# A change to a kernel

A Trainium2 kernel in Tile. Each change is traced through the code before it is run; then its result is given, and at the end why.

## The inputs

From the reference program:

~~~python
D_MODEL = 2048
BATCH = 1
SEQ = 256
DEPTH = 1
MEM_LEN = 256
D_FF = 5632
CONV_CH = 1536
CONV_WIDTH = 31
MLA_HEADS = 12
Q_LORA = 512
KV_LORA = 512
QK_NOPE = 128
QK_ROPE = 64
QK_DIM = QK_NOPE + QK_ROPE
V_HEAD = 128
MEM_HEADS = 4
MEM_HEAD_DIM = 256
N_BRANCH = 3
ROPE_THETA = 10000.0
EPS = 1e-6
Q_BLOCK = 128
IN_SIZES = (2 * CONV_CH, Q_LORA, KV_LORA, QK_ROPE, MEM_HEADS * MEM_HEAD_DIM, N_BRANCH * D_MODEL)
IN_COLS = 2 * CONV_CH + Q_LORA + KV_LORA + QK_ROPE + MEM_HEADS * MEM_HEAD_DIM + N_BRANCH * D_MODEL
kernel_name = "hybrid_gated_conformer_mla_memory_layer"
_first_inputs = setup_inputs
~~~

The reference program's inputs, by name, type and shape:

~~~text
x: float32 [1, 256, 2048]
mem: float32 [1, 256, 2048]
positions: int32 [1, 256]
g_ffn1: float32 [1, 2048]
w_ffn1_gu: float32 [1, 2048, 11264]
w_ffn1_down: float32 [1, 5632, 2048]
g_mix: float32 [1, 2048]
w_in: float32 [1, 2048, 11328]
b_gate: float32 [1, 6144]
conv_w: float32 [1, 31, 1536]
conv_b: float32 [1, 1536]
conv_ln_g: float32 [1, 1536]
conv_ln_b: float32 [1, 1536]
w_conv_out: float32 [1, 1536, 2048]
g_q_a: float32 [1, 512]
w_uq: float32 [1, 512, 2304]
g_kv_a: float32 [1, 512]
w_ukv: float32 [1, 512, 3072]
g_qnorm: float32 [1, 192]
g_knorm: float32 [1, 192]
w_mla_out: float32 [1, 1536, 2048]
g_mem: float32 [1, 2048]
w_mem_kv: float32 [1, 2048, 2048]
g_mqnorm: float32 [1, 256]
g_mknorm: float32 [1, 256]
w_mem_out: float32 [1, 1024, 2048]
w_out: float32 [1, 2048, 2048]
g_ffn2: float32 [1, 2048]
w_ffn2_gu: float32 [1, 2048, 11264]
w_ffn2_down: float32 [1, 5632, 2048]
~~~

## The kernel

This version passes the check below. Parts that the changes do not touch are left out, as marked.

~~~python
import heapq
import math
from contextlib import ExitStack
import numpy as np
import concourse.bass as bass
import concourse.tile as tile
from concourse import mybir
from concourse._compat import with_exitstack
from concourse.masks import make_identity
F32 = mybir.dt.float32
F32R = mybir.dt.float32r
I32 = mybir.dt.int32
AF = mybir.ActivationFunctionType
ALU = mybir.AluOpType
AX = mybir.AxisListType
P = 128
D = 2048
S = 256
D_FF = 5632
CONV_CH = 1536
CONV_W = 31
HEADS = 12
QK_NOPE = 128
QK_ROPE = 64
QK_DIM = 192
MEM_HEADS = 4
MEM_HD = 256
LORA = 512
EPS = 1e-6
ROPE_THETA = 10000.0
CB = 512
NCB = D // CB
PAD = CONV_W - 1
IN_CONV = 0
IN_CQ = 2 * CONV_CH
IN_CKV = IN_CQ + LORA
IN_KPE = IN_CKV + LORA
IN_MQ = IN_KPE + QK_ROPE
IN_GATE = IN_MQ + MEM_HEADS * MEM_HD
MASKED = -1.0e30
MAGIC = float(1.5 * 2.0 ** 23)
NB_RAW = 4
NB_H = 5
NB_L = 5
NB_GEN = 32
def split_const(value, widths):
    parts, rest = [], value
    for w in widths:
        e = math.floor(math.log2(abs(rest)))
        q = 2.0 ** (e - w + 1)
        part = math.floor(rest / q) * q
        parts.append(float(part))
        rest -= part
    parts.append(float(np.float32(rest)))
    return parts
def inv_freqs():
    return (ROPE_THETA ** (-np.arange(0, QK_ROPE, 2) / QK_ROPE)).astype(np.float32)
class Layer:
    def __init__(self, ctx, tc, d, out):
        self.tc, self.nc, self.d, self.out = tc, tc.nc, d, out
        pool = lambda **kw: ctx.enter_context(tc.tile_pool(**kw))
        self.cst = pool(name="cst", bufs=1)
        self.wp = pool(name="wp", bufs=1)
        self.gp = pool(name="gp", bufs=NB_GEN)
        self.sp = pool(name="sp", bufs=2)
        self.dp = pool(name="dp", bufs=1, space=bass.MemoryType.DRAM)
        self.accp = pool(name="accp", bufs=4, space=bass.MemoryType.PSUM)
        self.mp = pool(name="mp", bufs=4, space=bass.MemoryType.PSUM)
        self.n = 0
        self.clock = 0.0
        self.due = []
        self.pin = True
    def nm(self, s):
        self.n += 1
        return f"{s}_{self.n}"
    def gen(self, shape, dt=F32, name="g"):
        return self.gp.tile([P] + list(shape), dt, tag="gen", name=self.nm(name))
    def const(self, shape, dt=F32, name="c"):
        n = self.nm(name)
        return self.cst.tile(shape, dt, tag=n, name=n)
    def small(self, shape, name="st"):
        return self.sp.tile([P] + list(shape), F32, tag="small", bufs=24, name=self.nm(name))
    def acc(self):
        return self.accp.tile([P, CB], F32, tag="acc", name=self.nm("acc"))
    def misc(self):
        return self.mp.tile([P, CB], F32, tag="misc", name=self.nm("misc"))
    def junk(self):
        return self.sp.tile([P, CB], F32, tag="junk", bufs=2, name=self.nm("junk"))
    def defer(self, chunks, fn):
        self.n += 1
        heapq.heappush(self.due, (self.clock + chunks, self.n, fn))
    def tick(self, chunks):
        self.clock += chunks
        while self.due and self.due[0][0] <= self.clock:
            heapq.heappop(self.due)[2]()
    def until(self, ready):
        while not ready():
            heapq.heappop(self.due)[2]()
    def flush(self):
        self.until(lambda: not self.due)
    def pinned(self, ins, pin=False):
        return self.tc.keep_in_program_order(ins) if pin or self.pin else ins
    def chunk(self, W, k0, kk, c0, N):
        nc = self.nc
        raw = self.wp.tile([P, kk, N], F32, tag="raw", bufs=NB_RAW, name=self.nm("raw"))
        nc.sync.dma_start(out=raw, in_=W[k0 * P:(k0 + kk) * P, c0:c0 + N].rearrange("(k p) c -> p k c", p=P))
        wh = self.wp.tile([P, kk, N], F32R, tag="wh", bufs=NB_H, name=self.nm("wh"))
        self.pinned(nc.scalar.copy(wh, raw))
        wl = self.wp.tile([P, kk, N], F32R, tag="wl", bufs=NB_L, name=self.nm("wl"))
        self.pinned(nc.vector.tensor_tensor(out=wl, in0=raw, in1=wh.bitcast(F32), op=ALU.subtract))
        return wh, wl
    def linear(self, W, c0, N, xT, nk, before=None):
        nc = self.nc
        ps = [self.acc()[:, :N] for _ in range(2)]
        step = max(2, 1024 // N)
        k0s = list(range(0, nk, step))
        if before is not None:
            k0s.insert(1, 1)
        for k0, k1 in zip(k0s, k0s[1:] + [nk]):
            if before is not None:
                before(k0)
            kk = k1 - k0
            wh, wl = self.chunk(W, k0, kk, c0, N)
            for j in range(kk):
                kt = k0 + j
                xh, xl = xT(kt)
                st, sp = kt == 0, kt == nk - 1
                for tt in range(2):
                    t = slice(tt * P, tt * P + P)
                    nc.tensor.matmul(ps[tt], xh[:, t], wh[:, j, :], start=st, stop=False)
                    nc.tensor.matmul(ps[tt], xl[:, t], wh[:, j, :], start=False, stop=False)
                    nc.tensor.matmul(ps[tt], xh[:, t], wl[:, j, :], start=False, stop=sp)
            self.tick(kk * N / 1024.0)
        return ps
    def rsqrt_mean(self, ss, n, dim, out=None):
        gp = self.nc.gpsimd
        v = self.small([n], "v")
        gp.tensor_scalar(out=v, in0=ss, scalar1=1.0 / dim, scalar2=EPS, op0=ALU.mult, op1=ALU.add)
        r = self.small([n], "r") if out is None else out
        gp.tensor_tensor(out=r, in0=v, in1=self.mhalf[:, :n], op=ALU.pow)
        return r
    def sumsq(self, acc_ap, src, scale=1.0, pin=False):
        j = self.junk()
        shp = src.shape
        n = 1
        for s in shp[1:]:
            n *= s
        self.pinned(self.nc.scalar.activation(out=j[:, :n], in_=src, func=AF.Square, scale=scale,
                                              accum_out=acc_ap), pin)
    def split_from(self, h, l, src, scale=None):
        nc = self.nc
        if scale is None:
            nc.scalar.copy(h, src)
            nc.vector.tensor_tensor(out=l, in0=src, in1=h.bitcast(F32), op=ALU.subtract)
        else:
            nc.scalar.activation(out=h, in_=src, func=AF.Identity, scale=scale)
            nc.vector.scalar_tensor_tensor(out=l, in0=src, scalar=scale, in1=h.bitcast(F32),
                                           op0=ALU.mult, op1=ALU.subtract)
    def block_T(self, src, gain, delay=0.0, step=0.0):
        nc = self.nc
        t = {"left": 2}
        def piece(j0):
            if j0 == 0:
                t["h"] = self.gen([4, S], F32R, "tH")
                t["l"] = self.gen([4, S], F32R, "tL")
            h, l = t["h"], t["l"]
            ps = self.misc().rearrange("p (j t) -> p j t", j=2)
            for j in range(2):
                for tt in range(2):
                    nc.tensor.transpose(ps[:, j, tt * P:(tt + 1) * P],
                                        src[:, tt, (j0 + j) * P:(j0 + j + 1) * P], self.ident)
            g0 = gain(j0)
            if g0 is None or isinstance(g0, float):
                self.split_from(h[:, j0:j0 + 2, :], l[:, j0:j0 + 2, :], ps, g0)
            else:
                for j in range(2):
                    self.split_from(h[:, j0 + j, :], l[:, j0 + j, :], ps[:, j, :], gain(j0 + j))
            t["left"] -= 1
        for i in range(2):
            if delay + i * step > 0:
                self.defer(delay + i * step, lambda i=i: piece(2 * i))
            else:
                piece(2 * i)
        return t
    def xT_fn(self, blocks):
        def get(kt):
            t = blocks[kt // 4]
            self.until(lambda: t["left"] < 2 - kt % 4 // 2)
            return t["h"][:, kt % 4, :], t["l"][:, kt % 4, :]
        return get
    def stats(self, xs, dim, delay, step=1.0, pin=False, t=None):
        t = {} if t is None else t
        ss = self.small([2, len(xs)], "ss")
        def one(c):
            for tt in range(2):
                self.sumsq(ss[:, tt, c:c + 1], xs[c][:, tt], pin=pin)
        def last():
            t["r"] = self.finish_stats(ss, dim)
        for c in range(len(xs)):
            self.defer(delay + step * c, lambda c=c: one(c))
        self.defer(delay + step * len(xs), last)
        return t
    def get(self, t, key="r"):
        self.until(lambda: key in t)
        return t[key]
    def setup(self):
        nc, d = self.nc, self.d
        self.ident = self.const([P, P], name="ident")
        make_identity(nc, self.ident)
        self.mhalf = self.const([P, 16], name="mhalf")
        nc.gpsimd.memset(self.mhalf, -0.5)
    def load_gains(self, rows, name, eng):
        nc = self.nc
        total = sum(r.shape[0] // P for r in rows)
        st = self.junk()
        o, spans = 0, []
        for r in rows:
            n = r.shape[0] // P
            eng.dma_start(out=st[o:o + n, :P], in_=r.rearrange("(n p) -> n p", p=P))
            spans.append((o, n))
            o += n
        ps = self.misc()
        self.pinned(nc.tensor.transpose(ps[:, :total], st[:total, :P], self.ident[:total, :total]), name == "gains")
        cols = self.const([P, total], name=name)
        nc.scalar.copy(cols, ps[:, :total])
        return [cols[:, a:a + n] for a, n in spans]
    def setup_mixer(self):
        nc, d = self.nc, self.d
        (self.g_mix, self.g_ffn2, self.g_mem, self.ln_g, self.ln_b, self.cv_b, self.g_q_a, self.g_kv_a,
         gqn, gkn, gmq, gmk) = self.load_gains(
            [d["g_mix"], d["g_ffn2"], d["g_mem"], d["conv_ln_g"], d["conv_ln_b"], d["conv_b"], d["g_q_a"],
             d["g_kv_a"], d["g_qnorm"][0:P], d["g_knorm"][0:P], d["g_mqnorm"], d["g_mknorm"]], "gains", nc.gpsimd)
        self.g_nope = self.const([P, 1], name="g_nope")
        nc.vector.tensor_tensor(out=self.g_nope, in0=gqn, in1=gkn, op=ALU.mult)
        self.g_mm = self.const([P, 2], name="g_mm")
        nc.vector.tensor_tensor(out=self.g_mm, in0=gmq, in1=gmk, op=ALU.mult)
        self.cw = self.const([P, 12, CONV_W], name="cw")
        for b in range(3):
            st = self.junk()
            nc.gpsimd.dma_start(out=st[:CONV_W, :], in_=d["conv_w"][:, b * CB:(b + 1) * CB])
            ps = self.misc()
            for j in range(4):
                self.pinned(nc.tensor.transpose(ps[:, j * CONV_W:(j + 1) * CONV_W], st[:CONV_W, j * P:(j + 1) * P],
                                                self.ident[:CONV_W, :CONV_W]), True)
            nc.vector.tensor_copy(self.cw[:, 4 * b:4 * b + 4, :].rearrange("p a b -> p (a b)"),
                                  ps[:, :4 * CONV_W])
        self.mask = self.const([P, S], name="mask")
        nc.gpsimd.memset(self.mask, 0.0)
        nc.gpsimd.affine_select(out=self.mask, in_=self.mask, compare_op=ALU.is_ge, fill=MASKED, base=P,
                                pattern=[[-1, S]], channel_multiplier=1)
        self.ones = self.const([P, P], name="ones")
        nc.gpsimd.memset(self.ones, 1.0)
        self.eps = self.const([P, 1], name="eps")
        nc.gpsimd.memset(self.eps, EPS)
        self.rope_tables()
    def rope_tables(self):
# ... lines 257 to 267 left out
        W = self.gen([16, 2, H2], F32, "rope")
# ... lines 269 to 272 left out
        TWO_PI = 2.0 * math.pi
        BIG = 4096.0 * TWO_PI
        def nearest(out, src, per):
            v.tensor_scalar(out=fl(out), in0=fl(src), scalar1=1.0 / per, scalar2=MAGIC, op0=ALU.mult, op1=ALU.add)
            v.tensor_scalar(out=fl(out), in0=fl(out), scalar1=MAGIC, scalar2=None, op0=ALU.subtract)
        def sub(acc, n, c):
            v.scalar_tensor_tensor(out=fl(acc), in0=fl(n), scalar=-c, in1=fl(acc), op0=ALU.mult, op1=ALU.add)
        p = split_const(BIG, [7, 7, 7, 7])
# ... lines 281 to 296 left out
        LIM = 3.1415925
        v.tensor_scalar(out=fl(a), in0=fl(a), scalar1=LIM, scalar2=-LIM, op0=ALU.min, op1=ALU.max)
        sn, cs, hs = W[:, 5], W[:, 6], W[:, 7]
        nc.scalar.activation(out=fl(sn), in_=fl(a), func=AF.Sin)
        nc.scalar.activation(out=fl(hs), in_=fl(a), func=AF.Sin, scale=0.5)
        v.tensor_tensor(out=fl(cs), in0=fl(hs), in1=fl(hs), op=ALU.mult)
        v.tensor_scalar(out=fl(cs), in0=fl(cs), scalar1=-2.0, scalar2=1.0, op0=ALU.mult, op1=ALU.add)
        self.rope = {}
        for nmq in ("g_qnorm", "g_knorm"):
            g = self.const([P, QK_ROPE], name="gr")
            nc.gpsimd.dma_start(out=g, in_=d[nmq][P:QK_DIM].partition_broadcast(P))
            C = self.const([P, 2, QK_ROPE], name="ropeC")
            Sn = self.const([P, 2, QK_ROPE], name="ropeS")
            for half in range(2):
                hs_ = slice(half * H2, (half + 1) * H2)
                ho_ = slice((1 - half) * H2, (2 - half) * H2)
                v.tensor_tensor(out=C[:, :, hs_], in0=cs, in1=g[:, hs_].unsqueeze(1).to_broadcast([P, 2, H2]),
                                op=ALU.mult)
                v.tensor_tensor(out=Sn[:, :, hs_], in0=sn, in1=g[:, ho_].unsqueeze(1).to_broadcast([P, 2, H2]),
                                op=ALU.mult)
            v.tensor_scalar(out=Sn[:, :, 0:H2], in0=Sn[:, :, 0:H2], scalar1=-1.0, scalar2=None, op0=ALU.mult)
            self.rope[nmq] = (C, Sn)
    def gate_up(self, W, xT, rstd_, before=None, between=None):
        nc = self.nc
        hT = []
        for b in range(D_FF // CB):
            pg = self.linear(W, b * CB, CB, xT, D // P, before if b == 0 else None)
            rstd = self.get(rstd_)
            if b == 1 and between is not None:
                between()
            sg = self.gen([2, CB], F32, "sg")
            for tt in range(2):
                nc.scalar.activation(out=sg[:, tt], in_=pg[tt], func=AF.Silu, scale=rstd[:, tt:tt + 1])
            pu = self.linear(W, D_FF + b * CB, CB, xT, D // P)
            h = self.gen([2, CB], F32, "h")
            for tt in range(2):
                nc.vector.scalar_tensor_tensor(out=h[:, tt], in0=pu[tt], scalar=rstd[:, tt:tt + 1], in1=sg[:, tt],
                                               op0=ALU.mult, op1=ALU.mult)
            hT.append(self.block_T(h, lambda j: None, 1.5, 1.0))
        return hT
    def finish_stats(self, ss, dim):
        s2 = self.small([2], "s2")
        self.nc.vector.tensor_reduce(out=s2, in_=ss, axis=AX.X, op=ALU.add)
        return self.rsqrt_mean(s2, 2, dim)
    def gains(self, name, c):
        g = getattr(self, name)
        return lambda j: g[:, 4 * c + j:4 * c + j + 1]
    def run(self):
        nc, d = self.nc, self.d
        self.setup()
        x_v = d["x"].rearrange("(t p) c -> p t c", p=P)
        out_v = self.out.rearrange("(t p) c -> p t c", p=P)
        xs, blocks = [], []
        rstd = {}
        def load_x(k0):
            if k0 == 0:
                (self.g_ffn1,) = self.load_gains([d["g_ffn1"]], "g1", nc.scalar)
            c = k0 // 2
            if c < NCB and k0 % 2 == 0:
                x = self.gen([2, CB], F32, "x")
                n = CB // 2 if c == 0 else CB
                for o in range(0, CB, n):
                    nc.sync.dma_start(out=x[:, :, o:o + n], in_=x_v[:, :, c * CB + o:c * CB + o + n])
                xs.append(x)
            if k0 in (0, 2, 6, 10):
                c = (k0 + 2) // 4
                blocks.append(self.block_T(xs[c], self.gains("g_ffn1", c), 0.0, 0.1))
            self.pin = k0 < 2
            if k0 == 14:
                self.stats(xs, D, 0.1, 0.1, True, rstd)
        hT = self.gate_up(d["w_ffn1_gu"], self.xT_fn(blocks), rstd, load_x, self.setup_mixer)
        xd = [self.dp.tile([P, 2, CB], F32, tag=f"xd{c}", name=f"xd{c}") for c in range(NCB)]
        blocks = []
        for c in range(NCB):
            ps = self.linear(d["w_ffn1_down"], c * CB, CB, self.xT_fn(hT), D_FF // P)
            for tt in range(2):
                nc.vector.scalar_tensor_tensor(out=xs[c][:, tt], in0=ps[tt], scalar=0.5, in1=xs[c][:, tt],
                                               op0=ALU.mult, op1=ALU.add)
            nc.gpsimd.dma_start(out=xd[c], in_=xs[c])
            blocks.append(self.block_T(xs[c], self.gains("g_mix", c), 1.0, 1.0))
        rstd = self.stats(xs, D, 2.5, 1.0)
        merged = self.mixer(self.xT_fn(blocks), rstd)
        mT = merged
        xs, blocks = [], []
        for c in range(NCB):
            x = self.gen([2, CB], F32, "x1")
            nc.gpsimd.dma_start(out=x, in_=xd[c])
            xs.append(x)
        for c in range(NCB):
            ps = self.linear(d["w_out"], c * CB, CB, self.xT_fn(mT), D // P)
            for tt in range(2):
                nc.vector.tensor_tensor(out=xs[c][:, tt], in0=ps[tt], in1=xs[c][:, tt], op=ALU.add)
            blocks.append(self.block_T(xs[c], self.gains("g_ffn2", c), 1.0, 1.0))
        rstd = self.stats(xs, D, 2.5, 1.0)
        hT = self.gate_up(d["w_ffn2_gu"], self.xT_fn(blocks), rstd)
        for c in range(NCB):
            ps = self.linear(d["w_ffn2_down"], c * CB, CB, self.xT_fn(hT), D_FF // P)
            for tt in range(2):
                nc.vector.scalar_tensor_tensor(out=xs[c][:, tt], in0=ps[tt], scalar=0.5, in1=xs[c][:, tt],
                                               op0=ALU.mult, op1=ALU.add)
                nc.scalar.dma_start(out=out_v[:, tt, c * CB:(c + 1) * CB], in_=xs[c][:, tt])
    def mixer(self, xT, rstd_):
        nc, d = self.nc, self.d
        W = d["w_in"]
        KT = D // P
        aT = [self.gen([3, PAD + S], F32, "aT") for _ in range(4)]
        ys = [self.gen([4, S], F32, "y") for _ in range(3)]
        for a in aT:
            nc.gpsimd.memset(a[:, :, 0:PAD], 0.0)
        for b in range(3):
            p2 = self.linear(W, CONV_CH + b * CB, CB, xT, KT)
            if b == 0:
                r0 = self.get(rstd_)
                self.rmix = rstd = self.const([P, 2], name="rmix")
                nc.vector.tensor_copy(rstd, r0)
            sg = self.gen([2, CB], F32, "csg")
            for tt in range(2):
                nc.scalar.activation(out=sg[:, tt], in_=p2[tt], func=AF.Sigmoid, scale=rstd[:, tt:tt + 1])
            p1 = self.linear(W, b * CB, CB, xT, KT)
            a = self.gen([2, CB], F32, "ca")
            for tt in range(2):
                nc.vector.scalar_tensor_tensor(out=a[:, tt], in0=p1[tt], scalar=rstd[:, tt:tt + 1], in1=sg[:, tt],
                                               op0=ALU.mult, op1=ALU.mult)
            def piece(j0, a, b):
                ps = self.misc().rearrange("p (j t) -> p j t", j=2)
                for j in range(2):
                    for tt in range(2):
                        nc.tensor.transpose(ps[:, j, tt * P:(tt + 1) * P],
                                            a[:, tt, (j0 + j) * P:(j0 + j + 1) * P], self.ident)
                for j in range(2):
                    ch = 4 * b + j0 + j
                    dst = aT[ch // 3][:, ch % 3, :]
                    nc.scalar.copy(dst[:, PAD:], ps[:, j])
                    nc.scalar.activation(out=ys[ch // 4][:, ch % 4], in_=dst[:, 0:S], func=AF.Identity,
                                         scale=self.cw[:, ch, 0:1], bias=self.cv_b[:, ch:ch + 1])
            for i in range(2):
# ... lines 433 to 439 left out
        sskp = self.const([P, 2, 1], name="sskp")
        def q_head(h, src):
            i, hh = h // 2, h % 2
            sl = slice(hh * MEM_HD, (hh + 1) * MEM_HD)
            for tt in range(2):
                nc.scalar.activation(out=mq[i][:, tt, sl], in_=src[tt], func=AF.Identity, scale=rstd[:, tt:tt + 1])
            self.defer(1.0 + 1.5 * h, lambda: self.head_sumsq(ssq, mq, h))
        ps = self.linear(W, IN_KPE, QK_ROPE + MEM_HD, xT, KT)
        for tt in range(2):
# ... lines 449 to 452 left out
        ps = self.linear(W, IN_MQ + MEM_HD, 2 * MEM_HD, xT, KT)
        q_head(1, [p[:, 0:MEM_HD] for p in ps])
        q_head(2, [p[:, MEM_HD:] for p in ps])
        ps = self.linear(W, IN_MQ + 3 * MEM_HD, MEM_HD, xT, KT)
# ... lines 457 to 482 left out
        def gate(i, c):
            gates[i, c] = self.gate_block(W, xT, i, c)
# ... lines 485 to 495 left out
        fill += [[lambda c=c: gate(1, c)] for c in range(NCB)]
        for pr in range(HEADS // 2):
            self.mla_pair(pr, cqT, ckvT, krot, sskp, oT)
            for f in fill[pr]:
                f()
        yT = self.conv(aT, ys)
        def add(c, ps, g):
            for tt in range(2):
                t = self.sp.tile([P, CB], F32, tag="junk", bufs=2, name=self.nm("madd"))
                nc.vector.scalar_tensor_tensor(out=t, in0=g[:, tt], scalar=1.0, in1=ps[tt],
                                               op0=ALU.add, op1=ALU.mult)
                nc.vector.tensor_tensor(out=merged[c][:, tt], in0=t, in1=merged[c][:, tt], op=ALU.add)
        for c in range(NCB):
            gate(0, c)
        self.flush()
        for c in range(NCB):
            ps = self.linear(d["w_conv_out"], c * CB, CB, self.xT_fn(yT), 12)
            add(c, ps, gates.pop((0, c)))
        mT = []
        for c in range(NCB):
            ps = self.linear(d["w_mla_out"], c * CB, CB, self.xT_fn(oT), 12)
            add(c, ps, gates.pop((1, c)))
            mT.append(self.block_T(merged[c], lambda j: 0.5, 1.0, 1.0))
        return mT
    def gate_block(self, W, xT, i, c):
        nc = self.nc
        off = i * D + c * CB
        ps = self.linear(W, IN_GATE + off, CB, xT, D // P)
        bias = self.sp.tile([P, CB], F32, tag="bg", bufs=2, name=self.nm("bg"))
        nc.gpsimd.dma_start(out=bias, in_=self.d["b_gate"][off:off + CB].partition_broadcast(P))
        g = self.gen([2, CB], F32, "gate")
        for tt in range(2):
            nc.vector.scalar_tensor_tensor(out=g[:, tt], in0=ps[tt], scalar=self.rmix[:, tt:tt + 1], in1=bias,
                                           op0=ALU.mult, op1=ALU.add)
            nc.scalar.activation(out=g[:, tt], in_=g[:, tt], func=AF.Tanh, scale=0.5)
        return g
    def latent(self, W, c0, xT, KT, gain):
        nc = self.nc
        ps = self.linear(W, c0, CB, xT, KT)
        c = self.gen([2, CB], F32, "lat")
        for tt in range(2):
            nc.scalar.activation(out=c[:, tt], in_=ps[tt], func=AF.Identity, scale=self.rmix[:, tt:tt + 1])
        t = self.block_T(c, lambda j: gain[:, j:j + 1], 1.0, 1.0)
        rr = self.const([P, 2], name="rlat")
        def norm():
            ss = self.small([2], "ssl")
            for tt in range(2):
                self.sumsq(ss[:, tt:tt + 1], c[:, tt])
            self.rsqrt_mean(ss, 2, LORA, rr)
        self.defer(3.0, norm)
        return t, rr
    def conv(self, aT, ys):
        nc = self.nc
        for k in range(1, CONV_W):
            for ch in range(12):
                y = ys[ch // 4][:, ch % 4]
                nc.vector.scalar_tensor_tensor(out=y, in0=aT[ch // 3][:, ch % 3, k:k + S],
                                               scalar=self.cw[:, ch, k:k + 1], in1=y, op0=ALU.mult, op1=ALU.add)
        def channel_mean(tiles):
            t = self.gen([4, S], F32, "lns")
            nc.vector.tensor_tensor(out=t, in0=tiles[0], in1=tiles[1], op=ALU.add)
            nc.vector.tensor_tensor(out=t, in0=t, in1=tiles[2], op=ALU.add)
            nc.vector.tensor_tensor(out=t[:, 0:2], in0=t[:, 0:2], in1=t[:, 2:4], op=ALU.add)
            nc.vector.tensor_tensor(out=t[:, 0], in0=t[:, 0], in1=t[:, 1], op=ALU.add)
            ps = self.misc()
            nc.tensor.matmul(ps[:, :S], self.ones, t[:, 0], start=True, stop=True)
            return ps[:, :S]
        m = self.gen([4, S], F32, "lnm")
        yT = []
        def centre():
            nc.scalar.activation(out=m[:, 0], in_=channel_mean(ys), func=AF.Identity, scale=1.0 / CONV_CH)
            for y in ys:
                nc.vector.tensor_tensor(out=y, in0=y, in1=m[:, 0:1].to_broadcast([P, 4, S]), op=ALU.subtract)
            self.sq = [self.gen([4, S], F32, "lnq") for _ in range(3)]
            for y, q in zip(ys, self.sq):
                nc.scalar.activation(out=q, in_=y, func=AF.Square)
        def scale():
            nc.scalar.activation(out=m[:, 1], in_=channel_mean(self.sq), func=AF.Sqrt, scale=1.0 / CONV_CH,
                                 bias=self.eps)
            nc.vector.reciprocal(m[:, 2], m[:, 1])
        def third(b):
            y = ys[b]
            nc.vector.tensor_tensor(out=y, in0=y, in1=m[:, 2:3].to_broadcast([P, 4, S]), op=ALU.mult)
            for j in range(4):
                ch = 4 * b + j
                nc.scalar.activation(out=y[:, j], in_=y[:, j], func=AF.Silu, scale=self.ln_g[:, ch:ch + 1],
                                     bias=self.ln_b[:, ch:ch + 1])
            h = self.gen([4, S], F32R, "yH")
            l = self.gen([4, S], F32R, "yL")
            self.split_from(h, l, y)
            yT.append({"h": h, "l": l, "left": 0})
        self.defer(8.0, centre)
        self.defer(14.0, scale)
        for b in range(3):
            self.defer(17.0 + 3 * b, lambda b=b: third(b))
        return yT
    def memory_T(self):
        nc, d = self.nc, self.d
        mem_v = d["mem"].rearrange("(t p) c -> p t c", p=P)
        blocks, ms = [], []
        for c in range(NCB):
            m = self.gen([2, CB], F32, "mem")
            nc.gpsimd.dma_start(out=m, in_=mem_v[:, :, c * CB:(c + 1) * CB])
            ms.append(m)
            blocks.append(self.block_T(m, self.gains("g_mem", c), 6.0 + 5 * c, 2.5))
        return blocks, self.stats(ms, D, 6.0, 5.0)
    def head_sumsq(self, ss, tiles, h):
        i, hh = h // 2, h % 2
        for tt in range(2):
            self.sumsq(ss[:, i, tt, hh:hh + 1], tiles[i][:, tt, hh * MEM_HD:(hh + 1) * MEM_HD])
    def mem_attention(self, mq, mk, mv, ssq, ssk):
        nc = self.nc
        sq = self.const([P, 2, 2, 2], name="msq")
        nsq = self.const([P, 2, 2, 2], name="mnsq")
        rk = self.const([P, 2, 2, 2], name="mrk")
        scale = MEM_HD ** -0.5
        fl = lambda a: a.rearrange("p a b c -> p (a b c)")
        self.rsqrt_mean(fl(ssk), 8, MEM_HD, fl(rk))
# ... lines 614 to 618 left out
        def keys(h):
            i, hh = h // 2, h % 2
            hd = slice(hh * MEM_HD, (hh + 1) * MEM_HD)
            for tt in range(2):
                nc.vector.tensor_scalar(out=mk[i][:, tt, hd], in0=mk[i][:, tt, hd], scalar1=rk[:, i, tt, hh:hh + 1],
                                        scalar2=None, op0=ALU.mult)
        def turn(h, t):
            i, hh = h // 2, h % 2
            qk = t["qk"] = self.gen([2, 2, S], F32, "mqk")
            for w, src in ((0, mq[i]), (1, mk[i])):
                ps = self.misc().rearrange("p (j t) -> p j t", j=2)
                for dc in range(2):
                    for tt in range(2):
                        o = hh * MEM_HD + dc * P
                        nc.tensor.transpose(ps[:, dc, tt * P:(tt + 1) * P], src[:, tt, o:o + P], self.ident)
                if w == 0:
                    for dc in range(2):
                        nc.scalar.activation(out=qk[:, 0, dc], in_=ps[:, dc], func=AF.Identity,
                                             scale=self.g_mm[:, dc:dc + 1])
                else:
                    nc.vector.tensor_copy(qk[:, 1], ps)
# ... lines 640 to 683 left out
    def mla_pair(self, pr, cqT, ckvT, krot, sskp, oT):
# ... lines 685 to 694 left out
        for tt in range(2):
# ... lines 696 to 700 left out
            tmp = self.sp.tile([P, 2, QK_ROPE], F32, tag="rt", bufs=2, name=self.nm("rt"))
# ... lines 702 to 707 left out
        sq = self.small([2, 2], "sq")
        nsq = self.small([2, 2], "nsq")
        gp = nc.gpsimd
        for tt in range(2):
# ... lines 712 to 714 left out
        gp.tensor_scalar(out=fl(nsq), in0=fl(sq), scalar1=-1.0, scalar2=None, op0=ALU.mult)
# ... lines 716 to 718 left out
        for tt in range(2):
            for h in range(2):
                self.sumsq(ssk[:, tt, h:h + 1], k4[tt][:, h, 0], scale=rck[:, tt:tt + 1])
        for tt in range(2):
# ... lines 723 to 725 left out
        for tt in range(2):
            gp.tensor_scalar(out=rkn[:, tt], in0=rk[:, tt], scalar1=rck[:, tt:tt + 1], scalar2=None, op0=ALU.mult)
        for tt in range(2):
# ... lines 729 to 734 left out
        T = {}
        def turn():
            qkT = T["qk"] = self.gen([2, 2, S], F32, "qkT")
            roT = T["ro"] = self.sp.tile([P, 2, S], F32, tag="roT", bufs=2, name=self.nm("roT"))
            for w in range(2):
                ps = self.misc().rearrange("p (h t) -> p h t", h=2)
                for h in range(2):
                    for tt in range(2):
                        nc.tensor.transpose(ps[:, h, tt * P:(tt + 1) * P], qk[:, tt, w, h], self.ident)
                if w == 0:
                    nc.scalar.activation(out=qkT[:, 0], in_=ps, func=AF.Identity, scale=self.g_nope)
                else:
                    v.tensor_copy(qkT[:, 1], ps)
            ps = self.misc().rearrange("p (w t) -> p w t", w=2)
            for w in range(2):
                for tt in range(2):
                    nc.tensor.transpose(ps[:, w, tt * P:(tt + 1) * P], rv[:, tt, 0, w], self.ident)
            nc.scalar.copy(roT, ps)
# ... lines 753 to 777 left out
        def probs(h):
            e = T["e", h]
            ps = self.misc()
            for j in range(3):
                nc.tensor.transpose(ps[:, j * P:(j + 1) * P], e[:, j * P:(j + 1) * P], self.ident)
            nc.scalar.copy(e[:, 2 * S:2 * S + 3 * P], ps[:, 0:3 * P])
# ... lines 784 to 795 left out
@with_exitstack
def tile_hybrid_layer(ctx: ExitStack, tc: tile.TileContext, *aps):
    d = {n: a for n, a in zip(_INS, aps)}
    Layer(ctx, tc, {n: a[0] for n, a in d.items()}, aps[len(_INS)][0]).run()
_INS = ["x", "mem", "positions", "g_ffn1", "w_ffn1_gu", "w_ffn1_down", "g_mix", "w_in", "b_gate", "conv_w",
# ... lines 801 to 803 left out
_OUTS = [((1, S, D), "float32")]
def kernel(**inputs):
# ... lines 806 to 809 left out
    for name in _INS:
        a = np.ascontiguousarray(inputs[name])
        arrays[f"in_{name}_dram"] = a
        args.append(nc.dram_tensor(f"in_{name}_dram", a.shape, mybir.dt.from_np(a.dtype), kind="ExternalInput").ap())
    for i, (shape, dtype) in enumerate(_OUTS):
        dt = mybir.dt.from_np(np.dtype(dtype))
        args.append(nc.dram_tensor(f"out_{i}_dram", shape, dt, kind="ExternalOutput").ap())
# ... lines 817 to 821 left out
~~~

## The check

Each version is built for the chip and then run in the instruction-level simulator with its race detector on. The run must end, and the outputs must be finite and agree with the reference within bounds. A version can fail by a data race, a semaphore race, a deadlock, NaN or inf, wrong values, a read of memory that it has not written, or a refusal by the build. The simulator fills memory that was never written with NaN and refuses most reads of bytes that still belong to an earlier tile. Tile gives a tile its slot at its first write; tiles of one tag take their slots in the order in which the code first writes them, while other ready work may be reordered; a deadlock over slots is found when the kernel is built.

## Change 1, to the kernel above

~~~diff
--- before.py
+++ after.py
@@ -39,10 +39,12 @@
 IN_GATE = IN_MQ + MEM_HEADS * MEM_HD
 MASKED = -1.0e30
 MAGIC = float(1.5 * 2.0 ** 23)
-NB_RAW = 4
-NB_H = 5
-NB_L = 5
-NB_GEN = 32
+NB_GEN = 25
+PAIRS = D // (2 * P)
+STRASSEN = (0, 1, 2)
+FFN_SLOTS = [("raw", 3, 8192), ("h", 6, 4096), ("l", 6, 4096), ("t", 1, 6144), ("h4", 2, 2048), ("l4", 2, 2048)]
+MIX_SLOTS = [("raw", 4, 4096), ("g0", 2, 4096), ("wh", 5, 4096), ("g1", 1, 4096), ("wl", 5, 4096), ("g2", 1, 4096),
+             ("g3", 3, 4096), ("bg", 2, 2048)]
 def split_const(value, widths):
     parts, rest = [], value
     for w in widths:
@@ -60,16 +62,32 @@
         self.tc, self.nc, self.d, self.out = tc, tc.nc, d, out
         pool = lambda **kw: ctx.enter_context(tc.tile_pool(**kw))
         self.cst = pool(name="cst", bufs=1)
-        self.wp = pool(name="wp", bufs=1)
         self.gp = pool(name="gp", bufs=NB_GEN)
         self.sp = pool(name="sp", bufs=2)
         self.dp = pool(name="dp", bufs=1, space=bass.MemoryType.DRAM)
         self.accp = pool(name="accp", bufs=4, space=bass.MemoryType.PSUM)
         self.mp = pool(name="mp", bufs=4, space=bass.MemoryType.PSUM)
         self.n = 0
+        self.slots = None
         self.clock = 0.0
         self.due = []
         self.pin = True
+    def stage(self, slots):
+        if self.slots is not None:
+            self.slots.close()
+        self.slots = ExitStack()
+        self.wp = {}
+        for tag, bufs, size in slots:
+            pool = self.slots.enter_context(self.tc.tile_pool(name=self.nm(tag), bufs=bufs))
+            self.wp[tag] = (pool, bufs, size)
+        self.spare = [t for t, bufs, _ in slots for _ in range(bufs) if t[0] == "g"]
+    def slot(self, tag, shape, dt, name=None):
+        pool, bufs, size = self.wp[tag]
+        return pool.tile([P] + list(shape), dt, tag=tag, bufs=bufs, name=self.nm(name or tag))
+    def gen2(self, shape, dt=F32, name="g"):
+        tag = self.spare.pop(0)
+        self.spare.append(tag)
+        return self.slot(tag, shape, dt, name)
     def nm(self, s):
         self.n += 1
         return f"{s}_{self.n}"
@@ -102,11 +120,11 @@
         return self.tc.keep_in_program_order(ins) if pin or self.pin else ins
     def chunk(self, W, k0, kk, c0, N):
         nc = self.nc
-        raw = self.wp.tile([P, kk, N], F32, tag="raw", bufs=NB_RAW, name=self.nm("raw"))
+        raw = self.slot("raw", [kk, N], F32)
         nc.sync.dma_start(out=raw, in_=W[k0 * P:(k0 + kk) * P, c0:c0 + N].rearrange("(k p) c -> p k c", p=P))
-        wh = self.wp.tile([P, kk, N], F32R, tag="wh", bufs=NB_H, name=self.nm("wh"))
+        wh = self.slot("wh", [kk, N], F32R)
         self.pinned(nc.scalar.copy(wh, raw))
-        wl = self.wp.tile([P, kk, N], F32R, tag="wl", bufs=NB_L, name=self.nm("wl"))
+        wl = self.slot("wl", [kk, N], F32R)
         self.pinned(nc.vector.tensor_tensor(out=wl, in0=raw, in1=wh.bitcast(F32), op=ALU.subtract))
         return wh, wl
     def linear(self, W, c0, N, xT, nk, before=None):
@@ -316,24 +334,222 @@
                                 op=ALU.mult)
             v.tensor_scalar(out=Sn[:, :, 0:H2], in0=Sn[:, :, 0:H2], scalar1=-1.0, scalar2=None, op0=ALU.mult)
             self.rope[nmq] = (C, Sn)
-    def gate_up(self, W, xT, rstd_, before=None, between=None):
-        nc = self.nc
+    def pair_chunk(self, W3, pr, b, seven, first=False):
+        nc = self.nc
+        ka = slice(2 * pr * P, (2 * pr + 1) * P)
+        kb = slice((2 * pr + 1) * P, (2 * pr + 2) * P)
+        cs = slice(b * CB, (b + 1) * CB)
+        raw = self.slot("raw", [4, CB], F32)
+        def split(src, tags, n):
+            h = self.slot(tags[0], [n, CB], F32R)
+            self.pinned(nc.scalar.copy(h, src))
+            l = self.slot(tags[1], [n, CB], F32R)
+            self.pinned(nc.vector.tensor_tensor(out=l, in0=src, in1=h.bitcast(F32), op=ALU.subtract))
+            return [(h[:, i], l[:, i]) for i in range(n)]
+        if not seven:
+            if first:
+                for i, k in enumerate((ka, kb)):
+                    for g in range(2):
+                        nc.sync.dma_start(out=raw[:, 2 * i + g], in_=W3[k, g, cs])
+            else:
+                for i, k in enumerate((ka, kb)):
+                    nc.sync.dma_start(out=raw[:, 2 * i:2 * i + 2], in_=W3[k, :, cs])
+            return split(raw[:, 0:2], "hl", 2) + split(raw[:, 2:4], "hl", 2)
+        nc.sync.dma_start(out=raw[:, 0:2], in_=W3[ka, :, cs])
+        nc.sync.dma_start(out=raw[:, 2], in_=W3[kb, 1, cs])
+        nc.sync.dma_start(out=raw[:, 3], in_=W3[kb, 0, cs])
+        t = self.slot("t", [3, CB], F32)
+        add = lambda o, x, y: self.pinned(nc.vector.tensor_tensor(out=o, in0=x, in1=y, op=ALU.add))
+        add(t[:, 0:2], raw[:, 0:2], raw[:, 1:3])
+        add(raw[:, 1], t[:, 0], raw[:, 2])
+        add(t[:, 2], raw[:, 1], raw[:, 3])
+        b11, t2 = split(raw[:, 0:2], "hl", 2)
+        t1, t3 = split(t[:, 0:2], "hl", 2)
+        b22, b21 = split(raw[:, 2:4], "hl", 2)
+        (t4,) = split(t[:, 2:3], ("h4", "l4"), 1)
+        return b11, t2, t1, t3, b21, t4, b22
+    def mul(self, ps, x, w, st, sp):
+        nc = self.nc
+        (xh, xl), (wh, wl) = x, w
+        nc.tensor.matmul(ps, xh, wh, start=st, stop=False)
+        nc.tensor.matmul(ps, xl, wh, start=False, stop=False)
+        nc.tensor.matmul(ps, xh, wl, start=False, stop=sp)
+    def pair_forms(self, xn, pr, g):
+        nc = self.nc
+        seven = pr in STRASSEN
+        ps = self.misc().rearrange("p (j t) -> p j t", j=4)
+        o = 2 * (pr % 2)
+        for j, (k, tt) in enumerate(((0, 0), (0, 1), (1, 1), (1, 0)) if seven else ((0, 0), (0, 1), (1, 0), (1, 1))):
+            nc.tensor.transpose(ps[:, j], xn[:, tt, (o + k) * P:(o + k + 1) * P], self.ident)
+        if not seven:
+            hl = self.gen([2, 2, 2, P], F32R, "xN")
+            for k in range(2):
+                self.split_from(hl[:, 0, k], hl[:, 1, k], ps[:, 2 * k:2 * k + 2], g[:, 2 * pr + k:2 * pr + k + 1])
+            return [[(hl[:, 0, k, tt], hl[:, 1, k, tt]) for tt in range(2)] for k in range(2)]
+        x = self.gen([7, P], F32, "xf")
+        for k in range(2):
+            nc.scalar.activation(out=x[:, 2 * k:2 * k + 2], in_=ps[:, 2 * k:2 * k + 2], func=AF.Identity,
+                                 scale=g[:, 2 * pr + k:2 * pr + k + 1])
+        v = nc.vector
+        v.tensor_tensor(out=x[:, 4:6], in0=x[:, 1:3], in1=x[:, 0:2], op=ALU.subtract)
+        v.tensor_tensor(out=x[:, 6], in0=x[:, 5], in1=x[:, 0], op=ALU.add)
+        v.tensor_tensor(out=x[:, 1], in0=x[:, 3], in1=x[:, 6], op=ALU.subtract)
+        h = self.gen([7, P], F32R, "xsH")
+        l = self.gen([7, P], F32R, "xsL")
+        self.split_from(h, l, x)
+        f = [(h[:, i], l[:, i]) for i in range(7)]
+        return dict(a11=f[0], s3=f[1], a22=f[2], a12=f[3], s7=f[4], s5=f[5], s6=f[6])
+    def group(self, W3, b, forms, order, mid=None):
+        nc = self.nc
+        F = [self.acc() for _ in range(4)]
+        begun = set()
+        n7 = sum(s for _, s in order)
+        left = {0: len(order), 1: len(order), 2: len(order), 3: len(order) - n7}
+        Q = []
+        def put(i, x, w, last):
+            self.mul(F[i], x, w, i not in begun, last)
+            begun.add(i)
+        def plain(pr, w, f):
+            for i in range(4):
+                left[i] -= 1
+            for k in range(2):
+                for g in range(2):
+                    for tt in range(2):
+                        i = 2 * g + tt
+                        put(i, f[k][tt], w[2 * k + g], k == 1 and left[i] == 0)
+        def first(w, f):
+            b11, t2, t1, t3, b21, t4, b22 = w
+            if not Q:
+                Q.extend(self.misc() for _ in range(4))
+                self.n7 = 0
+            st, sp = self.n7 == 0, self.n7 == n7 - 1
+            self.n7 += 1
+            for q, x, y in zip(Q, ("a11", "s6", "s5", "s7"), (b11, t2, t1, t3)):
+                self.mul(q, f[x], y, st, sp)
+        def second(w, f):
+            b11, t2, t1, t3, b21, t4, b22 = w
+            for i, x, y in ((0, "a12", b21), (1, "a22", t4), (2, "s3", b22)):
+                left[i] -= 1
+                put(i, f[x], y, left[i] == 0)
+        E = None
+        waiting = []
+        done = 0
+        for pos, (pr, seven) in enumerate(order):
+            f = forms(pr)
+            w = self.pair_chunk(W3, pr, b, seven, b == 0 and pos == 0)
+            if seven:
+                first(w, f)
+                done += 1
+                if pos == 0 and n7 > 1:
+                    waiting.append((w, f))
+                else:
+                    for a in waiting:
+                        second(*a)
+                    waiting = []
+                    second(w, f)
+            else:
+                plain(pr, w, f)
+            if n7 and done == n7 and E is None and not waiting:
+                E = self.remainders(Q)
+                Q = None
+            self.tick(4.0)
+            if mid is not None:
+                mid(pos)
+        return F, E
+    def remainders(self, Q):
+        nc, v = self.nc, self.nc.vector
+        p1, q6, p5, p7 = Q
+        E = self.slotE()
+        nc.scalar.copy(E[:, 0], p1)
+        v.tensor_tensor(out=E[:, 1], in0=q6, in1=E[:, 0], op=ALU.subtract)
+        v.tensor_tensor(out=E[:, 2], in0=E[:, 1], in1=p5, op=ALU.subtract)
+        v.scalar_tensor_tensor(out=E[:, 1], in0=E[:, 1], scalar=-1.0, in1=p7, op0=ALU.mult, op1=ALU.subtract)
+        v.tensor_tensor(out=E[:, 3], in0=E[:, 2], in1=p7, op=ALU.add)
+        return E
+    def slotE(self):
+        e = [self.gen([2, CB], F32, "E") for _ in range(2)]
+        class Both:
+            def __getitem__(_, key):
+                return e[key[1] // 2][:, key[1] % 2]
+        return Both()
+    def gate_up(self, W, blocks, xs, gain, rstd_, mid=None, between=None):
+        nc = self.nc
+        W3 = W.rearrange("k (g f) -> k g f", g=2)
+        get = self.xT_fn(blocks)
+        def plain_forms(pr):
+            r = []
+            for k in range(2):
+                h, l = get(2 * pr + k)
+                r.append([(h[:, tt * P:tt * P + P], l[:, tt * P:tt * P + P]) for tt in range(2)])
+            return r
+        forms = {}
+        def prepare(c):
+            rstd = self.get(rstd_)
+            xn = self.gen([2, CB], F32, "xn")
+            for tt in range(2):
+                nc.scalar.activation(out=xn[:, tt], in_=xs[c][:, tt], func=AF.Identity, scale=rstd[:, tt:tt + 1])
+            for pr in (2 * c, 2 * c + 1):
+                forms[pr] = self.pair_forms(xn, pr, gain)
+        def mid0(pos):
+            if mid is not None:
+                mid(pos)
+            if pos >= PAIRS - 4:
+                prepare(pos - (PAIRS - 4))
         hT = []
+        def turn(h):
+            t = self.gen([4, S], F32, "hT")
+            hT.append(t)
+            for j0 in (0, 2):
+                ps = self.misc().rearrange("p (j t) -> p j t", j=2)
+                for j in range(2):
+                    for tt in range(2):
+                        nc.tensor.transpose(ps[:, j, tt * P:(tt + 1) * P],
+                                            h[:, tt, (j0 + j) * P:(j0 + j + 1) * P], self.ident)
+                nc.scalar.copy(t[:, j0:j0 + 2], ps)
+        order0 = [(pr, False) for pr in range(PAIRS)]
+        rest = [pr for pr in range(PAIRS) if pr not in STRASSEN]
+        mixed = [(STRASSEN[0], True), (STRASSEN[1], True), (rest[0], False), (STRASSEN[2], True)]
+        mixed += [(pr, False) for pr in rest[1:]]
         for b in range(D_FF // CB):
-            pg = self.linear(W, b * CB, CB, xT, D // P, before if b == 0 else None)
-            rstd = self.get(rstd_)
-            if b == 1 and between is not None:
-                between()
+            if b == 0:
+                F, E = self.group(W3, b, plain_forms, order0, mid0)
+                if between is not None:
+                    between()
+                rstd = self.get(rstd_)
+                scale = lambda tt: rstd[:, tt:tt + 1]
+            else:
+                F, E = self.group(W3, b, forms.get, mixed)
             sg = self.gen([2, CB], F32, "sg")
-            for tt in range(2):
-                nc.scalar.activation(out=sg[:, tt], in_=pg[tt], func=AF.Silu, scale=rstd[:, tt:tt + 1])
-            pu = self.linear(W, D_FF + b * CB, CB, xT, D // P)
             h = self.gen([2, CB], F32, "h")
             for tt in range(2):
-                nc.vector.scalar_tensor_tensor(out=h[:, tt], in0=pu[tt], scalar=rstd[:, tt:tt + 1], in1=sg[:, tt],
-                                               op0=ALU.mult, op1=ALU.mult)
-            hT.append(self.block_T(h, lambda j: None, 1.5, 1.0))
+                if E is None:
+                    nc.scalar.activation(out=sg[:, tt], in_=F[tt], func=AF.Silu, scale=scale(tt))
+                else:
+                    nc.vector.tensor_tensor(out=sg[:, tt], in0=F[tt], in1=E[:, tt], op=ALU.add)
+                    nc.scalar.activation(out=sg[:, tt], in_=sg[:, tt], func=AF.Silu)
+            for tt in range(2):
+                if E is None:
+                    nc.vector.scalar_tensor_tensor(out=h[:, tt], in0=F[2 + tt], scalar=scale(tt), in1=sg[:, tt],
+                                                   op0=ALU.mult, op1=ALU.mult)
+                else:
+                    nc.vector.tensor_tensor(out=h[:, tt], in0=F[2 + tt], in1=E[:, 2 + tt], op=ALU.add)
+            if E is not None:
+                nc.vector.tensor_tensor(out=h, in0=h, in1=sg, op=ALU.mult)
+            self.defer(4.0 * 5 - 1 if b + 1 < D_FF // CB else 1.0, lambda h=h: turn(h))
         return hT
+    def h_fn(self, hT):
+        done = []
+        def get(kt):
+            while len(done) < min(len(hT), kt // 4 + 2):
+                i = len(done)
+                self.until(lambda: i < len(hT))
+                new = self.gen if i < 8 else self.gen2
+                h, l = new([4, S], F32R, "tH"), new([4, S], F32R, "tL")
+                self.split_from(h, l, hT[i])
+                done.append((h, l))
+            h, l = done[kt // 4]
+            return h[:, kt % 4, :], l[:, kt % 4, :]
+        return get
     def finish_stats(self, ss, dim):
         s2 = self.small([2], "s2")
         self.nc.vector.tensor_reduce(out=s2, in_=ss, axis=AX.X, op=ALU.add)
@@ -346,29 +562,42 @@
         self.setup()
         x_v = d["x"].rearrange("(t p) c -> p t c", p=P)
         out_v = self.out.rearrange("(t p) c -> p t c", p=P)
+        self.stage(FFN_SLOTS)
         xs, blocks = [], []
         rstd = {}
-        def load_x(k0):
-            if k0 == 0:
-                (self.g_ffn1,) = self.load_gains([d["g_ffn1"]], "g1", nc.scalar)
-            c = k0 // 2
-            if c < NCB and k0 % 2 == 0:
-                x = self.gen([2, CB], F32, "x")
-                n = CB // 2 if c == 0 else CB
-                for o in range(0, CB, n):
-                    nc.sync.dma_start(out=x[:, :, o:o + n], in_=x_v[:, :, c * CB + o:c * CB + o + n])
-                xs.append(x)
-            if k0 in (0, 2, 6, 10):
-                c = (k0 + 2) // 4
-                blocks.append(self.block_T(xs[c], self.gains("g_ffn1", c), 0.0, 0.1))
-            self.pin = k0 < 2
-            if k0 == 14:
+        def load_x(c):
+            x = self.gen([2, CB], F32, "x")
+            n = CB // 2 if c == 0 else CB
+            for o in range(0, CB, n):
+                nc.sync.dma_start(out=x[:, :, o:o + n], in_=x_v[:, :, c * CB + o:c * CB + o + n])
+            xs.append(x)
+        def turn_x(c):
+            blocks.append(self.block_T(xs[c], self.gains("g_ffn1", c), 0.0, 0.1))
+        def mid(pos):
+            self.pin = False
+            if pos < 3:
+                turn_x(pos + 1)
+            if pos == 1:
+                self.setup_mixer()
+            if pos == 2:
                 self.stats(xs, D, 0.1, 0.1, True, rstd)
-        hT = self.gate_up(d["w_ffn1_gu"], self.xT_fn(blocks), rstd, load_x, self.setup_mixer)
+        (self.g_ffn1,) = self.load_gains([d["g_ffn1"]], "g1", nc.scalar)
+        for c in range(NCB):
+            load_x(c)
+        turn_x(0)
+        hT = self.gate_up(d["w_ffn1_gu"], blocks, xs, self.g_ffn1, rstd, mid)
+        self.flush()
+        self.stage(MIX_SLOTS)
         xd = [self.dp.tile([P, 2, CB], F32, tag=f"xd{c}", name=f"xd{c}") for c in range(NCB)]
+        xd2 = [self.dp.tile([P, 2, CB], F32, tag=f"xe{c}", name=f"xe{c}") for c in range(NCB)]
         blocks = []
+        xs = []
+        hidden = self.h_fn(hT)
         for c in range(NCB):
-            ps = self.linear(d["w_ffn1_down"], c * CB, CB, self.xT_fn(hT), D_FF // P)
+            x = self.gen([2, CB], F32, "x")
+            nc.gpsimd.dma_start(out=x, in_=x_v[:, :, c * CB:(c + 1) * CB])
+            xs.append(x)
+            ps = self.linear(d["w_ffn1_down"], c * CB, CB, hidden, D_FF // P)
             for tt in range(2):
                 nc.vector.scalar_tensor_tensor(out=xs[c][:, tt], in0=ps[tt], scalar=0.5, in1=xs[c][:, tt],
                                                op0=ALU.mult, op1=ALU.add)
@@ -388,19 +617,28 @@
                 nc.vector.tensor_tensor(out=xs[c][:, tt], in0=ps[tt], in1=xs[c][:, tt], op=ALU.add)
             blocks.append(self.block_T(xs[c], self.gains("g_ffn2", c), 1.0, 1.0))
         rstd = self.stats(xs, D, 2.5, 1.0)
-        hT = self.gate_up(d["w_ffn2_gu"], self.xT_fn(blocks), rstd)
+        self.stage(FFN_SLOTS)
         for c in range(NCB):
-            ps = self.linear(d["w_ffn2_down"], c * CB, CB, self.xT_fn(hT), D_FF // P)
-            for tt in range(2):
-                nc.vector.scalar_tensor_tensor(out=xs[c][:, tt], in0=ps[tt], scalar=0.5, in1=xs[c][:, tt],
+            nc.gpsimd.dma_start(out=xd2[c], in_=xs[c])
+        hT = self.gate_up(d["w_ffn2_gu"], blocks, xs, self.g_ffn2, rstd)
+        self.flush()
+        self.stage(MIX_SLOTS)
+        hidden = self.h_fn(hT)
+        for c in range(NCB):
+            x = self.gen([2, CB], F32, "x2")
+            nc.gpsimd.dma_start(out=x, in_=xd2[c])
+            ps = self.linear(d["w_ffn2_down"], c * CB, CB, hidden, D_FF // P)
+            for tt in range(2):
+                nc.vector.scalar_tensor_tensor(out=x[:, tt], in0=ps[tt], scalar=0.5, in1=x[:, tt],
                                                op0=ALU.mult, op1=ALU.add)
-                nc.scalar.dma_start(out=out_v[:, tt, c * CB:(c + 1) * CB], in_=xs[c][:, tt])
+                nc.scalar.dma_start(out=out_v[:, tt, c * CB:(c + 1) * CB], in_=x[:, tt])
+        self.slots.close()
     def mixer(self, xT, rstd_):
         nc, d = self.nc, self.d
         W = d["w_in"]
         KT = D // P
-        aT = [self.gen([3, PAD + S], F32, "aT") for _ in range(4)]
-        ys = [self.gen([4, S], F32, "y") for _ in range(3)]
+        aT = [self.gen2([3, PAD + S], F32, "aT") for _ in range(4)]
+        ys = [self.gen2([4, S], F32, "y") for _ in range(3)]
         for a in aT:
             nc.gpsimd.memset(a[:, :, 0:PAD], 0.0)
         for b in range(3):
@@ -521,7 +759,7 @@
         nc = self.nc
         off = i * D + c * CB
         ps = self.linear(W, IN_GATE + off, CB, xT, D // P)
-        bias = self.sp.tile([P, CB], F32, tag="bg", bufs=2, name=self.nm("bg"))
+        bias = self.slot("bg", [CB], F32)
         nc.gpsimd.dma_start(out=bias, in_=self.d["b_gate"][off:off + CB].partition_broadcast(P))
         g = self.gen([2, CB], F32, "gate")
         for tt in range(2):
~~~

### Trace

1. Diff in order.
 - Constants: `NB_GEN` goes from 32 to 25. `FFN_SLOTS` and `MIX_SLOTS` replace `NB_RAW`, `NB_H` and `NB_L`.
 - `__init__`: pool `wp` goes. `stage`, `slot` and `gen2` open and close per-phase pools; `spare` rotates the g tags.
 - `chunk`: takes raw/wh/wl through `slot`.
 - `pair_chunk`, `mul`, `pair_forms`, `group`, `remainders`: a seven-product scheme on 4 `acc` and 4 `misc` banks.
 - `gate_up`: rewritten, with single F32 `hT` tiles. `h_fn` splits them later.
 - `run`: stages, `xd2` in DRAM, `mid` hooks, two flushes.
 - `mixer`: `aT` and `ys` move to `gen2`. `gate_block`: the bias uses `slot("bg")`.

2. Space. Old: 14 weight slots and 32 gen slots of 4096, plus bg 4096: 57344 + 131072 + 4096 = 192512. New MIX: 16384 + 8192 + 20480 + 4096 + 20480 + 4096 + 12288 + 4096 = 90112; FFN is 88064. With gen 25 × 4096 = 102400 the larger total is 192512, unchanged. Largest new gen tile: `[2,2,2,P]`, 4096 bytes.

3. Is the algebra right? Seven order: x0=A11, x1=A21, x2=A22, x3=A12; raw=(b11,b12,b22,b21). Then t1=b11+b12, t3=b12+b22, t2=b11+b12+b22, t4=t2+b21; s7=A21−A11, s5=A22−A21, s6=s5+A11, s3=A12−s6. For `F[1]`, a22·t4 − (q6−p1) − p7 gives b11: A22−s6+A11=A21, b12: A22−s6−s7=0, b22: 0 likewise, b21: A22. `F[2]`: b11: s6−A11−s5=0, b12: s6−s5=A11, b22: s3+s6=A12. `F[3]` with E2+p7: b12: A21, b22: s3 is absent there, s6+s7=A22. All hold.

4. Operands. In `remainders` every vector instruction has one PSUM input (q6, p5 or p7) beside an SBUF E. `F[tt]` plus `E[:, tt]` is likewise one PSUM input; the Trainium skill allows at most one per VectorE instruction. Each F or Q tile fills its own bank, so `start=True` clears only that tile's bits.

5. Do Q's four banks starve `misc`? Q is taken at pos 0 and read out at pos 3, where `done == 3`. `turn` is deferred by 19; group ticks are 4, 8, 12, 16, 20, so it fires at pos 4, after the readout. Group 0 has no Q, so the transposes of `prepare` find banks. Closed by `4.0 * 5 - 1`.

6. Weight slots in a group: part of pos 0 (b21, t4, b22) is held in `waiting`, so pos 0 and pos 1 need at most 3+3 "h", 3+3 "l" and two h4/l4. Bufs are 6, 6, 2, 2. `second` on both runs at pos 1, then slots come free.

7. Gen slots in `gate_up`: forms are 3×2 + 5 = 11. In group 10: 11 + hT 9 + h 1 + E 2 = 23, then hT[9] makes 24. Within 25.

8. Down projection: `h_fn` holds 16 gen and 6 gen2 tiles. At c=3: 16 + xs 4 + blocks 0 and 1 (4) = 24, then tH 25 and tL 26. The tL write waits for hidden block 0, which is released by the matmuls for kt 2 and 3. Those need only weight slots; `pin` is False, so the wl subtract may go ahead. This wait ends.

9. `gen2` in the mixer: `h_fn` took g0 g0 g1 g2 g3 g3; aT takes g3 g0 g0 g1 and ys g2 g3 g3. The hidden tiles are last read at c=3 of the down projection, before these are needed. No cycle.

10. Mixer from the first write of the last `ys` up to the last pair: aT and ys stay live, so 25 + 7 offers what 32 did. After `conv`'s taps it differs: formerly the four aT slots, and later the ys slots, returned to "gen". Now they return to g0..g3, from which no later mixer tile draws: `lns`, `lnm`, `lnq`, `yH`, `yL`, gate all call `gen`.

11. What is live in "gen" when `centre` fires, 8 ticks into `gate(0, 0)`? The xT blocks: 4 × (tH, tL) = 8, needed by gates (0,0) to (0,3). Gates (1,0) to (1,3): 4, popped only in the last loop. oT: `xT_fn(oT)` with 12 k-tiles reads `t["h"]` and `t["l"]` of three blocks, 6 tiles of 4096 bytes. merged: 4 tiles of `[2, CB]`. Total 22. The lines that create oT and merged are left out; step 12 tests whether they could sit elsewhere.

12. Outside gen and the stage pools about 212,800 − 192512, about 20,300 bytes, remain, before junk 4096, roT 4096 and the constants. oT's 24576 bytes do not fit there, nor merged's 16384. As a cross-check on the old 32: at the last pair 8 + 7 + 6 + 4 + three gates + cqT and ckvT 4 = 32, which can run since those four fall free with the pair's linears. The count is consistent.

13. Sequence in tag order from 22: `lns` 23, `lnm` 24, `lns` released after the ones matmul, leaving 23; `lnq` 24, 25, and the third `lnq` needs a 26th slot. The first add of `scale` reads the first two `lnq` but writes a new `lns`, which comes after the third `lnq` in tag order, so none is released. `gate(0, 0)`'s g is first written after these in code order (tick 16 against 8 and 14).

14. Can other work free a slot? g(0,0) cannot get one, so its two acc banks stay held; `gate(0, 1)` takes the other two of four; `gate(0, 2)` gets no acc bank, so the xT blocks stay live. oT, merged and gates (1,c) are read only after `w_conv_out`, which needs yT, which needs `scale`. The cycle closes.

15. Does it survive a smaller base? The order continues lns, g00, six yH/yL tiles, g01. `gate(0, 3)` needs g01's readout for its banks, and xT blocks are first released in `gate(0, 3)`. That demands base + 1 + 6 + 1 ≤ 25, so base at most 17. The xT blocks, gates (1,c) and oT alone make 18. The old 32 slots allowed 30 here.

16. Remaining places: `xd2` is written before FFN2 and read after; `flush` precedes the stage changes after each `gate_up`; `bg` exists only in MIX, where `gate_block` runs. No fault there.

17. Ranking: the gen shortage in the mixer's tail does not depend on schedule and is found while slots are assigned at build, before any simulation. The Strassen part looks sound. The forecast is a slot deadlock; the remaining doubt lies in the left-out creation of oT and merged.

Verdict before the run: it deadlocks (chance of passing: 17 in 100).

### Result

The version deadlocked.

~~~text
DeadlockException: Deadlock detected!
Tile bg_2573_12367 (needed by I-12368, InstDMACopy from kernel.py::763) is waiting for a slot of tag 'bg' of pool 'bg_871' (bufs=2); all of that tag's slots are held by bg_2509_12025, bg_2539_12187.
Tile lnq_2508_12021 (needed by I-12024, InstActivation from kernel.py::809) is waiting for a slot of tag 'gen' of pool 'gp' (bufs=25); all of that tag's slots are held by gate_2191_10408, gate_2284_10769, gate_2377_11130, gate_2470_11491, lnm_2471_11856, lnq_2506_12019, lnq_2507_12020, merged_1979_9577, merged_2003_9687, merged_2074_9939, merged_2098_10049, oH_1748_8531, oH_1750_8533, oH_1752_8535, oL_1749_8532, oL_1751_8534, oL_1753_8536, tH_1046_5164, tH_1121_5587, tH_1208_6020, tH_971_4741, tL_1047_5165, tL_1122_5588, tL_1209_6021, tL_972_4742.
Tile acc_2541_12194 (needed by I-12202, InstMatmult from kernel.py::148) is waiting for a slot of tag 'acc' of pool 'accp' (bufs=4); all of that tag's slots are held by acc_2477_11857, acc_2478_11858, acc_2511_12032, acc_2512_12033.
Tile wh_2563_12306 (needed by I-12307, InstTensorCopy from kernel.py::126) is waiting for a slot of tag 'wh' of pool 'wh_866' (bufs=5); all of that tag's slots are held by wh_2544_12198, wh_2549_12225, wh_2552_12243, wh_2555_12261, wh_2560_12288.
Tile raw_2580_12394 (needed by I-12395, InstDMACopy from kernel.py::124) is waiting for a slot of tag 'raw' of pool 'raw_864' (bufs=4); all of that tag's slots are held by raw_2562_12304, raw_2565_12322, raw_2570_12349, raw_2577_12376.
If the tiles on a line above must be live at the same time, raise bufs= for their tag or give some of them another tag.
  line 1055, in kernel: with tile.TileContext(nc) as tc:
~~~

## Trying a fix

Steps 11 to 14 found it: the "gen" line lists their base of 22, `lnm` and two `lnq`, and `lnq_2508` lacks a 26th slot. `acc_2541`, `wh_2563`, `raw_2580` and `bg_2573` queue behind. The normalisation tiles must draw from the emptied `gen2` slots, in order of release.

~~~diff
--- before.py
+++ after.py
@@ -799,5 +799,5 @@
             nc.tensor.matmul(ps[:, :S], self.ones, t[:, 0], start=True, stop=True)
             return ps[:, :S]
-        m = self.gen([4, S], F32, "lnm")
+        m = self.slot("g3", [4, S], F32, "lnm")
         yT = []
         def centre():
@@ -805,5 +805,5 @@
             for y in ys:
                 nc.vector.tensor_tensor(out=y, in0=y, in1=m[:, 0:1].to_broadcast([P, 4, S]), op=ALU.subtract)
-            self.sq = [self.gen([4, S], F32, "lnq") for _ in range(3)]
+            self.sq = [self.slot(tag, [4, S], F32, "lnq") for tag in ("g0", "g0", "g1")]
             for y, q in zip(ys, self.sq):
                 nc.scalar.activation(out=q, in_=y, func=AF.Square)
@@ -819,6 +819,7 @@
                 nc.scalar.activation(out=y[:, j], in_=y[:, j], func=AF.Silu, scale=self.ln_g[:, ch:ch + 1],
                                      bias=self.ln_b[:, ch:ch + 1])
-            h = self.gen([4, S], F32R, "yH")
-            l = self.gen([4, S], F32R, "yL")
+            th, tl = (("g0", "g0"), ("g1", "g2"), ("g3", "g3"))[b]
+            h = self.slot(th, [4, S], F32R, "yH")
+            l = self.slot(tl, [4, S], F32R, "yL")
             self.split_from(h, l, y)
             yT.append({"h": h, "l": l, "left": 0})
~~~

The taps free one g3, both g0 and g1, which take `lnm` and the three `lnq`. `yH` and `yL` then reuse g0, g0, g1, the g2 of `ys[0]`, and the g3 slots of `ys[1]` and `lnm`. "gen" holds 22 plus `lns` and gates, at most 25 until `gate(0, 3)` frees the xT blocks. Space is unchanged. The risk is a fault in FFN2 or in the seven-product values that the deadlock hid; passing is likelier. Chance of passing: 80 in 100.

The patched version passed the check.

The run confirms that the shortage is gone, and the rest of change 1 passes too; nothing was run on a chip. The patch cures the fault for the check. "The normalisation tiles must draw from the emptied `gen2` slots" is too wide: `lns` still calls `self.gen` and passes. The `yL` in g2 waits for `ys[0]`. No run tested a hunk alone.

## Why change 1 failed

By the stated rule, tiles of one tag take slots in code order, and a slot serves its own tag alone: dead `aT` tiles in g0, g1 and g3 cannot serve a call of `self.gen`. Before the change they returned to "gen": 22 held, three `ys`, `lnm` and three `lnq` make 29 of 32.

On a chip. The build stops while the instructions are being ordered, so no program exists and nothing reaches a chip.

The trace in hindsight. Steps 11, 13 and 14 decided it, and the message confirms their counts.

Step 13 is false in "tick 16 against 8 and 14": `gate(0, 0)` ends at tick 8, so its tile is written just after `centre` and before `scale` at 14.

Step 15 is false in "lns, g00, six yH/yL tiles, g01": the order is g00, lns, g01, then the six, whose defers are 17, 20 and 23. Its bound of 17 falls with that order: `gate(0, 3)` waits for g01, which comes before the six, so they need not fit before the xT blocks are released. The most that must fit first is the base, `lnm`, three `lnq`, g00 and the lns of `scale`, so the base may be at most 19. The 18 tiles that the step names would fit; the full base of 22 does not.

Its "allowed 30" leaves out the `ys` that then lay in "gen". When `scale` writes its lns, the kernel before the change held 22, three `ys`, `lnm`, three `lnq`, g00 and that lns, 31 of 32.

Steps 11 and 12 rested on left-out lines for oT and merged; the message settles that both sit in "gen".

To carry over. When long-lived tiles move out of a shared tag and its bufs shrink, even by no more than their number, recount the tag after those tiles die, because tiles that later reused their slots may still ask the old tag.
